# A change to a kernel

A Trainium2 kernel in raw Bass for eight cores. Each change is traced through the code before it is run; then its result is given, and at the end why.

## The inputs

From the reference program:

~~~python
D_MODEL = 1024
BATCH = 8
SEQ = 2048
DEPTH = 1
D_LRU = D_MODEL // 2
LRU_BLOCKS = 8
LRU_BW = D_LRU // LRU_BLOCKS
LRU_C = 8.0
CONV_WIDTH = 4
N_HEADS = 8
HEAD_DIM = 64
KV_GROUPS = 2
HEADS_PER_GROUP = N_HEADS // KV_GROUPS
D_ATT = N_HEADS * HEAD_DIM
D_KV = KV_GROUPS * HEAD_DIM
CMP_LEN = 32
CMP_STRIDE = 16
CMP_HID = 256
SEL_BLOCK = 64
SEL_TOPK = 8
WINDOW = 512
Q_BLOCK = 128
N_BRANCH = 3
FORCED_SCORE = 1.0e4
EPS = 1e-6
NEG = -1e30
SPLIT_SIZES = (D_LRU, D_LRU, D_ATT, D_KV, D_KV, D_KV, D_KV, D_KV, D_KV, D_ATT, N_HEADS * N_BRANCH)
D_IN = 2 * D_LRU + 2 * D_ATT + 6 * D_KV + N_HEADS * N_BRANCH
D_CAT = D_LRU + D_ATT
def setup_inputs(seed: int = 0) -> dict:
    key = jax.random.key(seed)
    ks = jax.random.split(key, 24)
    def nrm(k, shape, scale):
        return jax.random.normal(k, shape, jnp.float32) * scale
    a0 = jax.random.uniform(ks[9], (DEPTH, D_LRU), jnp.float32, 0.9, 0.999)
    return {
        "x": nrm(ks[0], (BATCH, SEQ, D_MODEL), 1.0),
        "norm_g": 1.0 + nrm(ks[1], (DEPTH, D_MODEL), 0.02),
        "w_in": nrm(ks[2], (DEPTH, D_MODEL, D_IN), D_MODEL ** -0.5),
        "conv_w": nrm(ks[3], (DEPTH, CONV_WIDTH, D_LRU), CONV_WIDTH ** -0.5),
        "conv_b": nrm(ks[4], (DEPTH, D_LRU), 0.01),
        "lru_wa": nrm(ks[5], (DEPTH, LRU_BLOCKS, LRU_BW, LRU_BW), LRU_BW ** -0.5),
        "lru_ba": nrm(ks[6], (DEPTH, D_LRU), 0.01),
        "lru_wi": nrm(ks[7], (DEPTH, LRU_BLOCKS, LRU_BW, LRU_BW), LRU_BW ** -0.5),
        "lru_bi": nrm(ks[8], (DEPTH, D_LRU), 0.01),
        "lru_lambda": jnp.log(a0) - jnp.log1p(-a0),
        "q_norm_g": 1.0 + nrm(ks[10], (DEPTH, HEAD_DIM), 0.02),
        "kc_norm_g": 1.0 + nrm(ks[11], (DEPTH, HEAD_DIM), 0.02),
        "ks_norm_g": 1.0 + nrm(ks[12], (DEPTH, HEAD_DIM), 0.02),
        "kw_norm_g": 1.0 + nrm(ks[13], (DEPTH, HEAD_DIM), 0.02),
        "cmp_pos": nrm(ks[14], (DEPTH, CMP_LEN, HEAD_DIM), 0.1),
        "cmp_k_w1": nrm(ks[15], (DEPTH, CMP_LEN * HEAD_DIM, CMP_HID), (CMP_LEN * HEAD_DIM) ** -0.5),
        "cmp_k_w2": nrm(ks[16], (DEPTH, CMP_HID, HEAD_DIM), CMP_HID ** -0.5),
        "cmp_v_w1": nrm(ks[17], (DEPTH, CMP_LEN * HEAD_DIM, CMP_HID), (CMP_LEN * HEAD_DIM) ** -0.5),
        "cmp_v_w2": nrm(ks[18], (DEPTH, CMP_HID, HEAD_DIM), CMP_HID ** -0.5),
        "w_out": nrm(ks[19], (DEPTH, D_CAT, D_MODEL), D_CAT ** -0.5),
    }
~~~

## The kernel

This version passes the check below. Parts that the changes do not touch are left out, as marked.

~~~python
import numpy as np
import ml_dtypes
from contextlib import ExitStack
import concourse.bass as bass
import concourse.mybir as mybir
from concourse.bass_utils import run_bass_kernel_spmd
F32 = mybir.dt.float32
BF16 = mybir.dt.bfloat16
AF = mybir.ActivationFunctionType
ALU = mybir.AluOpType
S = 2048
D = 1024
DIN = 2840
NEGM = -240000.0
EPS = 1e-6
BF = ml_dtypes.bfloat16
def slopes():
    return [2.0 ** (-(h + 1)) for h in range(8)]
def host_consts():
    c = {}
    ident = np.eye(128, dtype=np.float32)
    blockones = np.kron(np.eye(2), np.ones((64, 64))).astype(np.float32)
    ones = np.ones((128, 128), np.float32)
    c["cb"] = np.concatenate([ident, blockones, ones], axis=1).astype(BF)
    cs = np.arange(127) * 16
    ce = cs + 32
    ss = np.arange(32) * 64
    se = ss + 64
    ov = np.clip(np.minimum(ce[:, None], se[None, :]) - np.maximum(cs[:, None], ss[None, :]), 0, None) / 32.0
    vck = np.zeros((128, 2, 97), np.float32)
    vck[:127, :, 64] = 1.0
    vck[:127, :, 65:] = ov[:, None, :]
    c["vck"] = vck.reshape(128, 194).astype(BF)
    k = np.arange(S)
    krs = np.zeros((64, S), np.float32)
    krs[0] = 1.0
    krs[1] = k % 128
    krs[2] = k // 128
    krs[3] = 1.0
    krs[32:] = k[None, :] // 64 == np.arange(32)[:, None]
    c["krs"] = krs.astype(BF)
    n = np.arange(254) % 127
    krc = np.zeros((20, 254), np.float32)
    krc[0] = 1.0
    krc[1] = 16.0 * (n % 8) + 31.0
    krc[2] = n // 8
    krc[3] = 1.0
    krc[4:] = n[None, :] // 8 == np.arange(16)[:, None]
    c["krc"] = krc.astype(BF)
    qrows = np.zeros((2, 32, 16, 4, 128), np.float32)
    for h, sl in enumerate(slopes()):
        g, j = h // 4, h % 4
        qrows[g, 0, :, j, :] = -8.0 * sl * np.arange(128)
        qrows[g, 1, :, j, :] = 8.0 * sl
        qrows[g, 2, :, j, :] = 8.0 * sl * 128.0
        qrows[g, 3, :, j, :] = -8.0 * sl * 128.0 * np.arange(16)[:, None]
        for m_ in range(16):
            qrows[g, 4 + m_, :m_, j, :] = NEGM
    c["qrows"] = qrows.reshape(2, 32, 4 * S).astype(BF)
    A = np.zeros((128, 16, 32), np.float32)
    Bm = np.zeros((128, 16, 32), np.float32)
    for tt in range(16):
        tpos = tt * 128 + np.arange(128)
        cur = (tpos // 64)[:, None]
        m = np.arange(32)[None, :]
        forced = (m == 0) | (m == cur) | (m == cur - 1)
        A[:, tt, :] = np.where(forced, 0.0, np.where(m <= cur, 1.0, 0.0))
        Bm[:, tt, :] = np.where(forced, 1.0e4, np.where(m <= cur, 0.0, -1.0))
    c["cf"] = np.concatenate([A.reshape(128, 512), Bm.reshape(128, 512)], axis=1).astype(np.float32)
    return c
CF_A, CF_B = 0, 512
CF_W = 1024
V_G, V_CW, V_CB, V_BA, V_BI, V_LAM, V_GQ, V_GKS, V_GKW, V_GKC, V_CV = 0, 8, 24, 28, 32, 36, 40, 41, 42, 43, 44
V_W = 46
class Sig:
    def __init__(self, nc, es, name, step=1):
        self.sem = es.enter_context(nc.semaphore(name))
        self.step = step
    def to(self, n):
        return self.sem, n * self.step
def proj_jobs():
    jobs = []
    for tg in range(4):
        jobs += [("x", c, tg) for c in range(4)]
        if tg:
            jobs += [("ks", 0, tg - 1), ("kw", 0, tg - 1)]
        if tg == 2:
            jobs += [("kc", kv, t_) for t_ in (0, 1) for kv in (0, 1)] + [("tv", i, 0) for i in range(4)]
        if tg == 3:
            jobs += [("kc", kv, t_) for t_ in (2, 3) for kv in (0, 1)] + [("tv", i, 0) for i in range(4, 8)]
    jobs += [("ks", 0, 3), ("kw", 0, 3)] + [("tv", i, 0) for i in range(8, 16)]
    jobs += [("z", c, tg) for tg in range(4) for c in range(4)]
    jobs += [("q", p, tg) for tg in (3, 0, 1, 2) for p in range(4)]
    jobs += [("tz", i, 0) for i in range(16)]
    return jobs
def tensor_order():
    o = [("SQ", 0, kc) for kc in range(8)]
    for tg in range(4):
        last = tg == 3
        gates = [("GA", c, tg) for c in range(4)]
        sq = [] if last else [("SQ", tg + 1, kc) for kc in range(8)]
        if tg == 0:
            o += [("MM", "x", 0, 0), ("MM", "x", 1, 0)] + sq[0:2] + [("MM", "x", 2, 0)] + sq[2:4] + [("MM", "x", 3, 0)] + sq[4:8] + gates
            continue
        o += [("MM", "x", c, tg) for c in range(4)]
        o += [("MM", "ks", 0, tg - 1), ("MM", "kw", 0, tg - 1), ("NS", "ks", 0, tg - 1), ("NS", "kw", 0, tg - 1)] + sq
        if tg == 1:
            o += gates
        else:
            for n, (kv, t_) in enumerate([(kv, t_) for t_ in (2 * tg - 4, 2 * tg - 3) for kv in (0, 1)]):
                o += [("MM", "kc", kv, t_), gates[n]]
            o += [("MM", "tv", 4 * (tg - 2) + i, 0) for i in range(4)]
    o += [("MM", "ks", 0, 3), ("MM", "kw", 0, 3), ("NS", "ks", 0, 3), ("NS", "kw", 0, 3)]
    o += [("MM", "tv", i, 0) for i in range(8, 16)]
    o += [("MM", "z", c, tg) for tg in range(4) for c in range(4)]
    o += [("C0",), ("C1",), ("C2",)]
    qs = [(p, tg) for tg in (3, 0, 1, 2) for p in range(4)]
    for n, (p, tg) in enumerate(qs):
        o.append(("MM", "q", p, tg))
        if n == 1:
            o.append(("C3",))
        if n >= 2:
            o.append(("NS", "q") + qs[n - 2])
        if n == 5:
            o.append(("C4",))
    o += [("MM", "tz", 0, 0), ("NS", "q") + qs[14], ("MM", "tz", 1, 0), ("NS", "q") + qs[15]]
    o += [("MM", "tz", i, 0) for i in range(2, 16)]
    return o
def scalar_order():
    o = [("SQ", 0, kc) for kc in range(8)] + [("RS", 0), ("CC",)]
    sq = [("SQ", 1, kc) for kc in range(8)]
    o += [("BA", 0, 0), ("BA", 1, 0)] + sq[0:2] + [("BA", 2, 0)] + sq[2:4] + [("BA", 3, 0)] + sq[4:8] + [("RS", 1)]
    o += [("SI", c, 0) for c in range(4)]
    for tg in range(1, 5):
        p = tg - 1
        if tg < 4:
            o += [("EA", 0, p), ("EA", 1, p), ("BA", 0, tg), ("EA", 2, p), ("EA", 3, p), ("BA", 1, tg), ("LN", 0, p), ("BA", 2, tg), ("LN", 1, p),
                  ("BA", 3, tg), ("LN", 2, p), ("LN", 3, p)]
        else:
            o += [("EA", c, p) for c in range(4)] + [("LN", c, p) for c in range(4)]
        o += [("NS", "ks", 0, p), ("NS", "kw", 0, p), ("NR", "ks", 0, p), ("NR", "kw", 0, p)]
        if tg < 3:
            o += [("SQ", tg + 1, kc) for kc in range(8)] + [("RS", tg + 1)]
        if tg == 1:
            o += [("SI", c, tg) for c in range(4)]
        elif tg < 4:
            for c, (kv, t_) in enumerate([(kv, t_) for t_ in (2 * tg - 4, 2 * tg - 3) for kv in (0, 1)]):
                o += [("KC", kv, t_), ("SI", c, tg)]
    o += [("ZS", c, tg) for tg in range(4) for c in range(4)] + [("C1",), ("C2",), ("C3",)]
    qs = [(p, tg) for tg in (3, 0, 1, 2) for p in range(4)]
    for n in range(18):
        if n < 16:
            o.append(("NS", "q") + qs[n])
        if n >= 2:
            o.append(("NR", "q") + qs[n - 2])
        if n == 5:
            o.append(("C4",))
    o += [("TZ", i) for i in range(16)]
    return o
def vector_order():
    o = [("XB", 0)] + [("CV", c, 0) for c in range(4)] + [("XB", 1)]
    for tg in range(1, 5):
        p = tg - 1
        o += [("A2", c, p) for c in range(4)]
        if tg < 4:
            o += [("CV", 0, tg), ("CV", 1, tg), ("SC", 0, p), ("CV", 2, tg), ("SC", 1, p), ("CV", 3, tg), ("SC", 2, p), ("SC", 3, p)]
        else:
            o += [("SC", c, p) for c in range(4)]
        o += [("NR", "ks", 0, p), ("NR", "kw", 0, p)]
        if tg < 3:
            o.append(("XB", tg + 1))
        if tg in (2, 3):
            o += [("KC", kv, t_) for t_ in (2 * tg - 4, 2 * tg - 3) for kv in (0, 1)]
            o += [("TV", 4 * (tg - 2) + i) for i in range(4)]
    o += [("TV", i) for i in range(8, 16)] + [("C0",)]
    qs = [(p, tg) for tg in (3, 0, 1, 2) for p in range(4)]
    for n in range(2, 18):
        o.append(("NR", "q") + qs[n - 2])
        if n == 5:
            o.append(("C4",))
    return o
def gpsimd_order():
    o = [("W", 0), ("XC", 0, 0), ("W", 3)] + [("XC", c, 0) for c in range(1, 4)] + [("IX", c, 0) for c in range(4)]
    for tg in range(1, 5):
        for c in range(4):
            if tg < 4:
                o.append(("XC", c, tg))
            o.append(("U", c, tg - 1))
        if tg == 1:
            o += [("W", 5), ("W", 1)]
        if tg < 4:
            o += [("IX", c, tg) for c in range(4)]
        if tg == 3:
            o.append(("W", 2))
    o += [("W1",), ("W", 4)]
    o += [("ZM", c, tg) for tg in range(4) for c in range(4)]
    return o
LAG = 4
N_PT = 6
N_T = 7
QORDER = [15, 0, 14, 1, 13, 2, 12, 3, 11, 4, 10, 5, 9, 6, 8, 7]
def attn_units():
    units, grp = [], 0
    seq = [("c", 0), ("c", 1), ("w", 0), ("s", 0)]
    for r in range(1, 16):
        seq.append(("w", r))
        if r + 1 < 16:
            seq.append(("c", r + 1))
        seq.append(("s", r))
    for kind, pos in seq:
        i = QORDER[pos]
        if kind == "c":
            mine = [dict(kt=0, mask="cmp")]
        elif kind == "w":
            mine = [dict(kt=kt, mask="atri" if kt == i - 4 else "diag" if kt == i else None) for kt in range(max(0, i - 4), i + 1)]
        else:
            mine = [dict(kt=kt, mask="diag" if kt == i else None) for kt in range(i + 1)]
        grp += 1
        for k, u in enumerate(mine):
            u.update(kind=kind, i=i, pos=pos, grp=grp, first=(k == 0), last=(k == len(mine) - 1), idx=len(units))
            units.append(u)
    return units
def attn_slots(units):
    slots, due, fill = [], {}, []
    n_units = len(units)
    def at(t, *items):
        due.setdefault(t, []).extend(items)
    ready, freed = set(), set()
    owner = {u["grp"]: (u["pos"], u["kind"]) for u in units}
    t = s_n = pv_n = om_from = 0
    while pv_n < n_units or due or fill:
        for item in sorted(due.pop(t, []), key=lambda e: e[0] != "TK"):
            if item[0] == "OMS":
                fill += [("OM", item[1], h, kc) for h in range(2) for kc in range(8)]
            else:
                slots.append(item)
                if item[0] == "ST":
                    ready.add(item[1])
                elif item[0] == "ADD":
                    freed.add((item[1], "cws"[item[2]]))
        u = units[s_n] if s_n < n_units and s_n - pv_n <= LAG else None
        held = u is None or (u["kind"] == "s" and u["first"] and u["pos"] not in ready)
        if not held:
            slots.append(("S", u))
            slots.append(("E", u))
            if u["mask"]:
                slots.append(("M", u))
            s_n += 1
        pv = units[pv_n] if pv_n < n_units and (pv_n < s_n - LAG or (held and pv_n < s_n)) else None
        if pv and pv["last"] and pv["grp"] > N_T and owner[pv["grp"] - N_T] not in freed:
            pv = None
        for k in range(4 if pv is None or pv["first"] else 1):
            if fill and t >= om_from:
                om = fill.pop(0)
                slots.append(om)
                if om[3] == 7:
                    slots.append(("OE", om[1], om[2]))
                    om_from = t + 3
                    if om[2] == 1 and om[1] + 2 < 16:
                        at(t + 4, ("XL", om[1] + 2))
        if pv:
            pv_n += 1
            slots.append(("PV", pv))
            if pv["last"]:
                slots.append(("NV", pv))
                p = pv["pos"]
                if pv["kind"] == "c":
                    at(t + 1, ("TK", p))
                    at(t + 4, ("ST", p))
                elif pv["kind"] == "w":
                    at(t + 1, ("ADD", p, 0))
                else:
                    at(t + 1, ("ADD", p, 1))
                    at(t + 2, ("ADD", p, 2))
                    at(t + 5, ("TR", p))
                    at(t + 7, ("OMS", p))
        t += 1
    return slots
def build():
    nc = bass.Bass("TRN2", target_bir_lowering=False)
    es = ExitStack()
    with es:
        def din(name, shape, dt=F32):
            return nc.dram_tensor(name, list(shape), dt, kind="ExternalInput").ap()
        xT = din("xT", [D, S])
        xn = din("xn", [S, D])
        w_in = din("w_in", [D, DIN])
        w_out = din("w_out", [D, D])
# ... lines 289 to 302 left out
        y = nc.dram_tensor("y", [S, D], F32, kind="ExternalOutput").ap()
        def sb(name, shape, dt):
            return es.enter_context(nc.sbuf_tensor(name, list(shape), dt))
# ... lines 306 to 312 left out
        SG = sb("SG", [128, 16 * 24], F32)
# ... lines 314 to 327 left out
        TB = sb("TB", [128, 2240], BF16)
        PSA = es.enter_context(nc.psum_tensor("ps", [128, 4096], F32))
        PS = [PSA[:, i * 512:(i + 1) * 512] for i in range(8)]
# ... lines 331 to 336 left out
        Y = [A1[:, i * 2048:(i + 1) * 2048] for i in range(4)]
        Yhead = A1[:, 0:8192].rearrange("p (c g t) -> p c g t", c=4, g=4)[:, :, 1:4, 0:3]
        XC = [scr[:, 1024 + k * 512:1536 + k * 512] for k in range(4)]
        IT = [T0[:, k * 512:(k + 1) * 512] for k in range(2)]
        RT = [catT[:, 4 * S + k * 1024:4 * S + (k + 1) * 1024].bitcast(F32) for k in range(4)]
        MT = [catT[:, 6 * S + k * 1024:6 * S + (k + 1) * 1024].bitcast(F32) for k in range(4)]
# ... lines 343 to 355 left out
        WBUF = {0: (0, 1), 3: (1, 1), 1: (2, 1), 5: (3, 1), 2: (0, 2), 4: (1, 2)}
        WCOL = {"x": 0, "z": 1, "q": 2, "kc": 3, "ks": 3, "kw": 3, "tz": 4, "tv": 5}
# ... lines 358 to 360 left out
        SQC = scr[0:64, 2048:2302]
        KCR = T0[0:64, 0:254]
        w_outb = A2[:, 0:8192].rearrange("p (kc c) -> p kc c", kc=8)
        PT = [A2[:, 8192 + r * 1024:8192 + (r + 1) * 1024] for r in range(N_PT)]
        TR = [A3[:, k * 512:(k + 1) * 512] for k in range(N_T)]
# ... lines 366 to 368 left out
        SB = [PSA[:, 0:1024], PSA[:, 1024:2048]]
        OB = PSA[:, 2048:3072]
        OBc = OB.rearrange("p (g x) -> p g x", g=2)[:, :, 0:388].rearrange("p g (j c) -> p g j c", j=4)
        OBv = OB.rearrange("p (g x) -> p g x", g=2)[:, :, 0:260].rearrange("p g (j c) -> p g j c", j=4)
        PP = PS[6]
        MB = PS[7]
# ... lines 375 to 382 left out
        LO, HI = slice(0, 64), slice(64, 128)
        def tgs(tg):
            return slice(tg * 512, (tg + 1) * 512)
        jobs = proj_jobs()
        pj_at = {j: n + 1 for n, j in enumerate(jobs)}
        units = attn_units()
        aslots = attn_slots(units)
        n_units = len(units)
        NORMS = [("ks", 0, tg) if k == 0 else ("kw", 0, tg) for tg in range(4) for k in range(2)]
        NORMS += [("q", p, tg) for tg in (3, 0, 1, 2) for p in range(4)]
        norm_at = {j: n + 1 for n, j in enumerate(NORMS)}
        sq_at = {}
        for o in tensor_order():
            if o[0] in ("SQ", "NS"):
                sq_at[o[1:]] = len(sq_at) + 1
        def m_of(c, tg):
            return 4 * tg + c + 1
        def z_of(c, tg):
            return 4 * tg + c + 1
        def conv_of(m):
            return 3 * m if m <= 4 else 4 * m - 4
        def norm_bank(m):
            return 6 if m <= 8 else 4 + m % 2
        def norm_t2(m):
            return T2[:, 512:1024] if m <= 8 else T2[:, (m % 2) * 512:(m % 2 + 1) * 512]
        def sig(name, step=1):
            return Sig(nc, es, name, step)
# ... lines 410 to 463 left out
        a_vc = sig("a_vc")
        a_nln = sig("a_nln")
        a_nrs = sig("a_nrs")
        v_nm = sig("v_nm")
        v_tv = sig("v_tv")
        a_sz = sig("a_sz")
# ... lines 470 to 485 left out
        v_oe = sig("v_oe")
        ev_of = {(u["pos"], u["kind"]): u["grp"] for u in units}
        mk_at = {}
        for u in units:
            if u["mask"]:
                mk_at[u["idx"]] = len(mk_at) + 1
        sel_at = {s[1]: k + 1 for k, s in enumerate([s for s in aslots if s[0] == "ST"])}
        tr_at = {s[1]: k + 1 for k, s in enumerate([s for s in aslots if s[0] == "TR"])}
        ad_at = {s[1:]: k + 1 for k, s in enumerate([s for s in aslots if s[0] == "ADD"])}
        oe_at = {s[1:]: k + 1 for k, s in enumerate([s for s in aslots if s[0] == "OE"])}
        BRANCH = {"c": 0, "s": 1, "w": 2}
        def t_of(pos, kind):
            return TR[(ev_of[(pos, kind)] - 1) % N_T]
        def t_free(n):
            pos, kind = [k for k, v in ev_of.items() if v == n - N_T][0]
            return g_ad.to(ad_at[(pos, "cws".index(kind))])
        def tensor_program(pe):
            pe.wait_ge(*d_c.to(1))
            seen_w, seen_x = set(), 0
            for o in tensor_order():
                if o[0] == "SQ":
                    tg, kc = o[1:]
                    n = sq_at[(tg, kc)]
                    if kc == 0 and tg:
                        pe.wait_ge(*a_rs.to(2 * tg - 1))
                    pe.matmul(PS[7], ones, T1[:, (n % 2) * 512:(n % 2 + 1) * 512], start=(kc == 0), stop=(kc == 7))._wait_ge(*a_sq.to(n)).then_inc(p_sq.sem, 1)
                elif o[0] == "MM":
                    kind, i, tg = o[1:]
                    gi = WCOL[kind]
                    b, fill = WBUF[gi]
                    if gi not in seen_w:
                        seen_w.add(gi)
                        pe.wait_ge(*d_w[b].to(fill))
                    need = 8 * (i // 4 + 1) if kind in ("tv", "tz") else 8 * (tg + 1)
                    if need > seen_x:
                        seen_x = need
                        pe.wait_ge(*v_xb.to(need))
                    n = pj_at[o[1:]]
                    if n > 4:
                        pk, pi, ptg = jobs[n - 5]
                        if pk == "x":
                            pe.wait_ge(*v_cv.to(conv_of(m_of(pi, ptg))))
                        elif pk == "z":
                            pe.wait_ge(*a_zs.to(z_of(pi, ptg)))
                        elif pk == "kc":
                            pe.wait_ge(*v_kc2.to(2 * (2 * ptg + pi) + 2))
                            pe.wait_ge(*a_kc2.to(2 * (2 * ptg + pi) + 2))
                        elif pk == "tz":
                            pe.wait_ge(*a_sz.to(pi + 1))
                        elif pk == "tv":
                            pe.wait_ge(*v_tv.to(2 * pi + 2))
                        else:
                            pe.wait_ge(*v_nm.to(norm_at[(pk, pi, ptg)]))
                    bank = PS[(n - 1) % 4]
                    if kind in ("tv", "tz"):
                        cols = 280 if kind == "tv" else 512
                        wv = wst[b][:, 0:8 * cols].rearrange("p (kc c) -> p kc c", kc=8)
                        for kc in range(8):
                            mm = pe.matmul(bank[:, 0:cols], xb[kc][:, i * 128:(i + 1) * 128], wv[:, kc, :], start=(kc == 0), stop=(kc == 7))
                    else:
                        off = {"x": i * 128, "z": i * 128, "q": i * 128, "kc": i * 128, "ks": 256, "kw": 384}[kind]
                        wv = wst[b].rearrange("p (kc c) -> p kc c", kc=8)
                        for kc in range(8):
                            mm = pe.matmul(bank, wv[:, kc, off:off + 128], xb[kc][:, tgs(tg)], start=(kc == 0), stop=(kc == 7))
                    mm.then_inc(p_pj.sem, 1)
                elif o[0] == "GA":
                    c, tg = o[1:]
                    m = m_of(c, tg)
                    if m == 1:
                        pe.wait_ge(*d_cp.to(1))
                    else:
                        pe.wait_ge(*a_ga.to(m - 1))
                    pe.matmul(PS[4], wab[:, c * 128:(c + 1) * 128], XC[m % 4], start=True, stop=True)._wait_ge(*g_xc.to(m)).then_inc(p_ga.sem, 1)
                    if m > 1:
                        pe.wait_ge(*a_gi.to(m - 1))
                    pe.matmul(PS[5], wib[:, c * 128:(c + 1) * 128], XC[m % 4], start=True, stop=True).then_inc(p_gi.sem, 1)
                elif o[0] == "NS":
                    m, n = norm_at[o[1:]], sq_at[o[1:]]
                    if m in (9, 10):
                        pe.wait_ge(*a_gi.to(16))
                        pe.wait_ge(*a_hid.to(4))
                    elif m > 10:
                        pe.wait_ge(*a_nln.to(m - 2))
                    elif m > 1:
                        pe.wait_ge(*a_nln.to(m - 1))
                    pe.matmul(PS[norm_bank(m)], blockones, T1[:, (n % 2) * 512:(n % 2 + 1) * 512], start=True, stop=True)._wait_ge(*a_sq.to(n)).then_inc(p_sq.sem, 1)
                elif o[0] == "C0":
                    pe.wait_ge(*d_w1.to(1))
                    pe.wait_ge(*a_rs.to(7))
                    for kv in range(2):
                        for half in range(2):
                            for c in range(16):
                                mm = pe.matmul(PS[7][:, 400 + kv * 2 + half:401 + kv * 2 + half], w1_[kv][:, c, half * 128:(half + 1) * 128],
                                               posb[:, c:c + 1], start=(c == 0), stop=(c == 15))
                    mm.then_inc(p_bp.sem, 1)
                elif o[0] in ("C1", "C2"):
                    kv = 0 if o[0] == "C1" else 1
                    if kv == 0:
                        pe.wait_ge(*a_nln.to(8))
                        pe.wait_ge(*v_kc2.to(16))
                        pe.wait_ge(*a_kc2.to(16))
                    else:
                        pe.wait_ge(*a_gi.to(16))
                    hid = PS[6 - kv]
                    for g in range(2):
                        for half in range(2):
                            o0 = (half * 2 + g) * 127
                            for c in range(16):
                                mm = pe.matmul(hid[:, o0:o0 + 127], w1_[kv][:, c, half * 128:(half + 1) * 128],
                                               KB2[kv][g][:, c % 8, c // 8:c // 8 + 127], start=(c == 0), stop=(c == 15))
                    mm.then_inc(p_hid.sem, 1)
                elif o[0] == "C3":
                    pe.wait_ge(*v_bp.to(1))
                    pe.wait_ge(*a_hid.to(2))
                    for g in range(2):
                        for half in range(2):
                            mm = pe.matmul(PS[7][0:64, g * 127:(g + 1) * 127], w2_[0][:, half, :],
                                           hidT[:, half * 254 + g * 127:half * 254 + (g + 1) * 127], start=(half == 0), stop=(half == 1))
                    mm.then_inc(p_kc2.sem, 1)
                    pe.wait_ge(*a_hid.to(4))
                    for g in range(2):
                        for half in range(2):
                            mm = pe.matmul(PS[6][0:127, 256 + g * 64:256 + (g + 1) * 64],
                                           hidT[:, 508 + half * 254 + g * 127:508 + half * 254 + (g + 1) * 127], w2_[1][:, half, :],
                                           start=(half == 0), stop=(half == 1))
                    mm.then_inc(p_vc2.sem, 1)
                elif o[0] == "C4":
                    pe.wait_ge(*a_vc.to(1))
                    pe.matmul(PS[6][0:64, 0:254], blockones[0:64, 0:64], SQC, start=True, stop=True)._wait_ge(*a_kcs.to(1)).then_inc(p_kcn.sem, 1)
            pe.wait_ge(*a_sz.to(16))
            pe.wait_ge(*a_nln.to(24))
            pe.wait_ge(*a_kcr.to(1))
            pe.wait_ge(*d_qe.to(1))
            pe.wait_ge(*d_ke.to(1))
            pe.wait_ge(*d_kx.to(1))
            pe.wait_ge(*d_kcr.to(1))
            pe.wait_ge(*v_kc.to(1))
            pe.wait_ge(*a_vc.to(1))
            pe.wait_ge(*v_tv.to(32))
            seen_q = set()
            mb_free = v_kc.to(1)
            om_n = 0
            for s in aslots:
                if s[0] == "S":
                    u = s[1]
                    i, kt, kind = u["i"], u["kt"], u["kind"]
                    bank = SB[u["idx"] % 2]
                    qc = slice(i * 512, (i + 1) * 512)
                    if i // 4 not in seen_q:
                        seen_q.add(i // 4)
                        pe.wait_ge(*d_qx[i // 4].to(1))
                    if kind == "s" and u["first"]:
                        pe.wait_ge(*v_selc.to(2 * sel_at[u["pos"]]))
                    if u["idx"] >= 2:
                        pe.wait_ge(*a_e.to(u["idx"] - 1))
                    for g in range(2):
                        o = bank[:, g * 512:(g + 1) * 512]
                        if kind == "c":
                            mm = pe.matmul(o[0:127, :], Kc[0:84, g * 127:(g + 1) * 127], Qg[g][0:84, qc], start=True, stop=True)
                        elif kind == "w":
                            mm = pe.matmul(o, Kt[2 + g][0:68, kt * 128:(kt + 1) * 128], Qg[g][0:68, qc], start=True, stop=True)
                        else:
                            mm = pe.matmul(o, Kt[g][:, kt * 128:(kt + 1) * 128], Qg[g][:, qc], start=True, stop=True)
                    mm.then_inc(p_s.sem, 1)
                elif s[0] == "PV":
                    u = s[1]
                    P = PT[u["idx"] % N_PT]
                    if u["first"] and u["grp"] > 1:
                        pe.wait_ge(*v_ob.to(u["grp"] - 1))
                    if u["mask"]:
                        pe.wait_ge(*g_mk.to(mk_at[u["idx"]]))
                    else:
                        pe.wait_ge(*a_e.to(u["idx"] + 1))
                    for g in range(2):
                        for j in range(4):
                            c0 = (g * 4 + j) * 128
                            if u["kind"] == "c":
                                mm = pe.matmul(OB[:, g * 512 + j * 97:g * 512 + (j + 1) * 97], P[0:127, c0:c0 + 128],
                                               vctok[0:127, g * 97:(g + 1) * 97], start=(j == 0), stop=True, skip_group_check=True)
                            else:
                                mm = pe.matmul(OB[:, g * 512 + j * 65:g * 512 + (j + 1) * 65], P[:, c0:c0 + 128],
                                               vtok_v[:, 0 if u["kind"] == "s" else 1, u["kt"], g, :], start=(u["first"] and j == 0), stop=u["last"],
                                               skip_group_check=True)
                    if u["last"]:
                        mm.then_inc(p_pv.sem, 1)
                elif s[0] == "ST":
                    n = sel_at[s[1]]
                    pe.wait_ge(*mb_free)
                    pe.wait_ge(*v_sel.to(2 * n))
                    pe.transpose(MBt, selt[:, (n % 2) * 128:(n % 2 + 1) * 128], ident).then_inc(p_selT.sem, 1)
                    mb_free = v_selc.to(2 * n)
                elif s[0] == "TR":
                    pos = s[1]
                    pe.wait_ge(*mb_free)
                    pe.wait_ge(*g_ad.to(ad_at[(pos, 2)]))
                    for c in range(4):
                        mm = pe.transpose(MBc[:, c * 128:(c + 1) * 128], cattm[pos % 2][:, c * 128:(c + 1) * 128], ident)
                    mm.then_inc(p_tr.sem, 1)
                    mb_free = v_tr.to(pos + 1)
                elif s[0] == "OM":
                    pos, h, kc = s[1:]
                    i = QORDER[pos]
                    if kc == 0:
                        if om_n == 0:
                            pe.wait_ge(*d_wo.to(1))
                        else:
                            pe.wait_ge(*v_oe.to(om_n))
                        om_n += 1
                    if kc == 4 and h == 0:
                        pe.wait_ge(*v_tr.to(pos + 1))
                    if kc < 4:
                        lhs = catT[:, kc * S + i * 128:kc * S + (i + 1) * 128]
                    else:
                        lhs = catn[pos % 3][:, (kc - 4) * 128:(kc - 3) * 128]
                    mm = pe.matmul(PP, lhs, w_outb[:, kc, h * 512:(h + 1) * 512], start=(kc == 0), stop=(kc == 7))
                    if kc == 7:
                        mm.then_inc(p_om.sem, 1)
        def scalar_program(act):
            for o in scalar_order():
                if o[0] == "SQ":
                    tg, kc = o[1:]
                    n = sq_at[(tg, kc)]
                    act.wait_ge(*d_x[tg % 2][kc].to(tg // 2 + 1))
                    if n > 2:
                        act.wait_ge(*p_sq.to(n - 2))
                    act.activation(T1[:, (n % 2) * 512:(n % 2 + 1) * 512], Xs[tg % 2][kc], AF.Square).then_inc(a_sq.sem, 1)
                elif o[0] == "RS":
                    tg = o[1]
                    if tg == 0:
                        act.wait_ge(*d_v.to(1))
                    else:
                        act.wait_ge(*v_xb.to(8 * tg))
                    act.activation(rstd, PS[7], AF.Ln, bias=eps_ap, scale=1.0 / D)._wait_ge(*p_sq.to(sq_at[(tg, 7)])).then_inc(a_rs.sem, 1)
                    act.activation(rstd, rstd, AF.Exp, scale=-0.5)._wait_ge(*a_rs.to(2 * tg + 1)).then_inc(a_rs.sem, 1)
                elif o[0] == "CC":
                    act.activation(small[:, 0:4], vt[:, V_LAM:V_LAM + 4], AF.Exp, scale=-1.0).then_inc(a_cc.sem, 1)
                    act.activation(small[:, 0:4], small[:, 0:4], AF.Ln, bias=one_ap, scale=1.0)._wait_ge(*a_cc.to(1)).then_inc(a_cc.sem, 1)
                elif o[0] == "BA":
                    c, tg = o[1:]
                    j = 3 if tg else 0
                    act.activation(Y[c][:, tg * 512 + j:(tg + 1) * 512], PS[(pj_at[("x", c, tg)] - 1) % 4][:, j:512], AF.Identity,
                                   bias=vt[:, V_CB + c:V_CB + c + 1], scale=vt[:, V_CW + c * 4 + 3:V_CW + c * 4 + 4])._wait_ge(
                        *p_pj.to(pj_at[("x", c, tg)])).then_inc(a_ba.sem, 1)
                elif o[0] == "SI":
                    c, tg = o[1:]
                    m = m_of(c, tg)
                    if m > 4:
                        act.wait_ge(*v_sc.to(m - 4))
                    act.activation(RT[c], PS[4], AF.Sigmoid, bias=vt[:, V_BA + c:V_BA + c + 1], scale=1.0)._wait_ge(*p_ga.to(m)).then_inc(a_ga.sem, 1)
                    if m > 2:
                        act.wait_ge(*g_ix.to(m - 2))
                    act.activation(IT[m % 2], PS[5], AF.Sigmoid, bias=vt[:, V_BI + c:V_BI + c + 1], scale=1.0)._wait_ge(*p_gi.to(m)).then_inc(a_gi.sem, 1)
                elif o[0] == "EA":
                    c, tg = o[1:]
                    m = m_of(c, tg)
                    if m == 1:
                        act.wait_ge(*v_cc.to(1))
                    act.activation(RT[c], RT[c], AF.Exp, scale=small[:, c:c + 1])._wait_ge(*a_ga.to(m)).then_inc(a_ea.sem, 1)
                elif o[0] == "LN":
                    c, tg = o[1:]
                    m = m_of(c, tg)
                    act.activation(MT[c], MT[c], AF.Ln, bias=one_ap, scale=-1.0)._wait_ge(*v_a2.to(m)).then_inc(a_ln.sem, 1)
                    act.activation(MT[c], MT[c], AF.Exp, scale=0.5)._wait_ge(*a_ln.to(m)).then_inc(a_mul.sem, 1)
                elif o[0] == "KC":
# ... lines 750 to 754 left out
                    for l in range(2):
                        act.activation(KB2[kv][1][l * 64:(l + 1) * 64, :, tg * 32:(tg + 1) * 32], src[:, l], AF.Copy).then_inc(a_kc2.sem, 1)
                elif o[0] == "NS":
                    n = sq_at[o[1:]]
                    act.wait_ge(*p_pj.to(pj_at[o[1:]]))
                    act.activation(T1[:, (n % 2) * 512:(n % 2 + 1) * 512], PS[(pj_at[o[1:]] - 1) % 4], AF.Square)._wait_ge(*p_sq.to(n - 2)).then_inc(a_sq.sem, 1)
                elif o[0] == "NR":
                    m, n = norm_at[o[1:]], sq_at[o[1:]]
                    t2 = norm_t2(m)
                    if m > 10:
                        act.wait_ge(*v_nm.to(m - 2))
                    elif m > 8:
                        act.wait_ge(*v_nm.to(8))
                        act.wait_ge(*v_xb.to(32))
                    elif m > 1:
                        act.wait_ge(*v_nm.to(m - 1))
                    act.activation(t2, PS[norm_bank(m)], AF.Ln, bias=eps_ap, scale=1.0 / 64)._wait_ge(*p_sq.to(n)).then_inc(a_nln.sem, 1)
                    act.activation(t2, t2, AF.Exp, scale=-0.5)._wait_ge(*a_nln.to(m)).then_inc(a_nrs.sem, 1)
                elif o[0] == "ZS":
                    c, tg = o[1:]
                    m, n = z_of(c, tg), pj_at[("z", c, tg)]
                    act.wait_ge(*(g_zm.to(m - 2) if m > 2 else g_ix.to(16)))
                    act.activation(IT[m % 2], PS[(n - 1) % 4], AF.Silu)._wait_ge(*p_pj.to(n)).then_inc(a_zs.sem, 1)
                elif o[0] in ("C1", "C2"):
                    kv = 0 if o[0] == "C1" else 1
                    act.wait_ge(*p_hid.to(kv + 1))
                    act.wait_ge(*v_bp.to(1))
                    for half in range(2):
                        act.activation(hidT[:, kv * 508 + half * 254:kv * 508 + (half + 1) * 254], PS[6 - kv][:, half * 254:(half + 1) * 254],
                                       AF.Silu, bias=small[:, 4 + kv * 2 + half:5 + kv * 2 + half], scale=1.0).then_inc(a_hid.sem, 1)
                elif o[0] == "C3":
                    act.wait_ge(*d_cf.to(1))
                    act.activation(SQC, PS[7][0:64, 0:254], AF.Square)._wait_ge(*p_kc2.to(1)).then_inc(a_kcs.sem, 1)
                    act.activation(vctok[0:127, :].rearrange("p (g x) -> p g x", g=2)[:, :, 0:64],
                                   PS[6][0:127, 256:384].rearrange("p (g d) -> p g d", g=2), AF.Copy)._wait_ge(*p_vc2.to(1)).then_inc(a_vc.sem, 1)
                elif o[0] == "C4":
                    act.wait_ge(*g_zm.to(16))
                    act.activation(KCR, PS[6][0:64, 0:254], AF.Ln, bias=eps_ap[0:64, :], scale=1.0 / 64)._wait_ge(*p_kcn.to(1)).then_inc(a_kcr.sem, 1)
                    act.activation(KCR, KCR, AF.Exp, scale=-0.5)._wait_ge(*a_kcr.to(1)).then_inc(a_kcr.sem, 1)
                elif o[0] == "TZ":
                    i = o[1]
                    n = pj_at[("tz", i, 0)]
                    if i == 0:
                        act.wait_ge(*p_hid.to(2))
# ... lines 799 to 805 left out
        def vector_program(dve):
            dve.wait_ge(*d_v.to(1))
            dve.tensor_copy(Yhead, vt[:, V_CB:V_CB + 4].unsqueeze(2).unsqueeze(3).to_broadcast([128, 4, 3, 3])).then_inc(v_y0.sem, 1)
            for o in vector_order():
# ... lines 810 to 816 left out
                elif o[0] == "CV":
                    c, tg = o[1:]
                    m = m_of(c, tg)
                    P = PS[(pj_at[("x", c, tg)] - 1) % 4]
                    lo, hi = tg * 512, (tg + 1) * 512
                    n = conv_of(m - 1)
                    def cw(k):
                        return vt[:, V_CW + c * 4 + k:V_CW + c * 4 + k + 1]
# ... lines 825 to 858 left out
                elif o[0] == "TV":
                    i = o[1]
                    n = pj_at[("tv", i, 0)]
                    P = PS[(n - 1) % 4]
# ... lines 863 to 867 left out
                elif o[0] == "NR":
# ... lines 869 to 873 left out
                    if kind == "q":
# ... lines 875 to 877 left out
                        dve.scalar_tensor_tensor(qd, P.rearrange("p (a t) -> p a t", a=4), vt[:, gcol:gcol + 1],
                                                 t2.rearrange("p (a t) -> p a t", a=4), ALU.mult, ALU.mult).then_inc(v_nm.sem, 1)
                    else:
                        dve.scalar_tensor_tensor(Kt[0 if kind == "ks" else 2][:, tgs(tg)], P, vt[:, gcol:gcol + 1], t2, ALU.mult, ALU.mult).then_inc(v_nm.sem, 1)
                elif o[0] == "C0":
                    dve.tensor_copy(small_bp, PS[7][:, 400:404])._wait_ge(*p_bp.to(1)).then_inc(v_bp.sem, 1)
                elif o[0] == "C4":
# ... lines 885 to 887 left out
            for s in aslots:
                if s[0] == "NV":
                    u = s[1]
                    n, pos, kind, i = u["grp"], u["pos"], u["kind"], u["i"]
                    T = t_of(pos, kind).rearrange("p (g j d) -> p g j d", g=2, j=4)
                    O = OBc if kind == "c" else OBv
# ... lines 894 to 934 left out
                elif s[0] == "OE":
                    n = oe_at[s[1:]]
                    pos, h = s[1:]
                    X = xre[pos % 2][:, h * 512:(h + 1) * 512]
                    dve.wait_ge(*d_xre[pos % 2].to(pos // 2 + 1))
                    dve.tensor_tensor(X, X, PP, ALU.add)._wait_ge(*p_om.to(n)).then_inc(v_oe.sem, 1)
        def gpsimd_program(pool):
# ... lines 942 to 945 left out
            for o in gpsimd_order():
# ... lines 947 to 978 left out
                elif o[0] == "ZM":
# ... lines 980 to 982 left out
                    pool.tensor_tensor(catT[:, c * S + tg * 512:c * S + (tg + 1) * 512], Y[c][:, tgs(tg)], IT[m % 2], ALU.mult)._wait_ge(*a_zs.to(m)).then_inc(g_zm.sem, 1)
            pool.dma_start(out=w_outb, in_=w_out.rearrange("(kc p) c -> p kc c", p=128))._wait_ge(*p_pj.to(len(jobs))).then_inc(d_wo.sem, 16)
            for s in aslots:
                if s[0] == "M":
# ... lines 987 to 996 left out
                elif s[0] == "ADD":
                    pos, k = s[1:]
                    i = QORDER[pos]
                    if k == 0:
                        T = t_of(pos, "w")
                        pool.tensor_tensor(T, T, t_of(pos, "c"), ALU.add)._wait_ge(*v_ob.to(ev_of[(pos, "w")])).then_inc(g_ad.sem, 1)
                    elif k == 1:
                        T = t_of(pos, "s")
# ... lines 1005 to 1011 left out
        def sync_program(sp):
# ... lines 1013 to 1028 left out
            sp.dma_start(out=Kt[3][64:68, :], in_=krs_d[0:4, :]).then_inc(d_ke.sem, 16)
            sp.wait_ge(*v_nm.to(8))
            for b in (0, 2):
                sp.dma_start(out=Kt[b + 1][LO, :], in_=Kt[b][HI, :]).then_inc(d_km.sem, 16)
# ... lines 1033 to 1036 left out
            sp.dma_start(out=Qg[1][64:96, :], in_=qrows_d[1]).then_inc(d_qe.sem, 16)
            for n, tg in enumerate((3, 0, 1, 2)):
                qc = slice(tg * 2048, (tg + 1) * 2048)
                sp.wait_ge(*v_nm.to(8 + 4 * (n + 1)))
                sp.dma_start(out=Qg[1][LO, qc], in_=Qg[0][HI, qc]).then_inc(d_qm[tg].sem, 16)
                sp.wait_ge(*d_qm[tg].to(1))
                sp.dma_start(out=Qg[0][64:96, qc], in_=qrows_d[0][:, qc]).then_inc(d_qx[tg].sem, 16)
            sp.wait_ge(*p_vc2.to(1))
            def load_x(pos):
                i = QORDER[pos]
                if pos >= 2:
                    sp.wait_ge(*d_ost[pos % 2].to(pos // 2))
                sp.dma_start(out=xre[pos % 2], in_=xn[i * 128:(i + 1) * 128, :]).then_inc(d_xre[pos % 2].sem, 16)
# ... lines 1050 to 1066 left out
def prep_shared(inp):
# ... lines 1068 to 1081 left out
    for col, name in ((V_GQ, "q_norm_g"), (V_GKS, "ks_norm_g"), (V_GKW, "kw_norm_g"), (V_GKC, "kc_norm_g")):
        vec[:, col] = np.tile(inp[name][0], 2)
# ... lines 1084 to 1102 left out
def kernel(**inputs):
# ... lines 1104 to 1107 left out
    for b in range(8):
        mm = dict(shared)
        mm["xT"] = np.ascontiguousarray(inp["x"][b].T, dtype=np.float32)
        mm["xn"] = np.ascontiguousarray(inp["x"][b], dtype=np.float32)
        in_maps.append(mm)
    res = run_bass_kernel_spmd(nc, in_maps, core_ids=list(range(8)))
    out = np.stack([np.asarray(r["y"]) for r in res.results], axis=0)
    return out.astype(np.float32)
~~~

## The check

Each version is built for the chip and then run in the instruction-level simulator with its race detector on. The run must end, and the outputs must be finite and agree with the reference within bounds. A version can fail by a data race, a semaphore race, a deadlock, NaN or inf, wrong values, a read of memory that it has not written, or a refusal by the build. The simulator fills memory that was never written with NaN and refuses most reads of bytes that still belong to an earlier tile. The race detector takes semaphore waits and drains, with what follows from them, as order. Queue order serves between TensorE's matmuls and transposes, except in the row-tile case below; on another engine it does not order a compute instruction's write after an earlier compute instruction's read, whatever the distance. It also counts as data races, when nothing orders them, two engines on one PSUM bank and 32-partition quadrant, reads included; two matmuls from different row tiles of one tiling mode into one bank and quadrant; and two Pool instructions in which different Q7 cores both read or both write the same 16 partitions, the cores being counted from each operand's start partition. A wait on an engine's compute instruction covers its earlier compute instructions. Most reads of SBUF or PSUM bytes last written under another tensor's name are refused, padding included.

## Change 1, to the kernel above

~~~diff
--- before.py
+++ after.py
@@ -90,8 +90,8 @@
             jobs += [("kc", kv, t_) for t_ in (2, 3) for kv in (0, 1)] + [("tv", i, 0) for i in range(4, 8)]
     jobs += [("ks", 0, 3), ("kw", 0, 3)] + [("tv", i, 0) for i in range(8, 16)]
     jobs += [("z", c, tg) for tg in range(4) for c in range(4)]
+    jobs += [("tz", i, 0) for i in range(16)]
     jobs += [("q", p, tg) for tg in (3, 0, 1, 2) for p in range(4)]
-    jobs += [("tz", i, 0) for i in range(16)]
     return jobs
 def tensor_order():
     o = [("SQ", 0, kc) for kc in range(8)]
@@ -113,18 +113,16 @@
     o += [("MM", "ks", 0, 3), ("MM", "kw", 0, 3), ("NS", "ks", 0, 3), ("NS", "kw", 0, 3)]
     o += [("MM", "tv", i, 0) for i in range(8, 16)]
     o += [("MM", "z", c, tg) for tg in range(4) for c in range(4)]
-    o += [("C0",), ("C1",), ("C2",)]
+    o += [("C0",), ("C1",), ("C2",), ("MM", "tz", 0, 0), ("MM", "tz", 1, 0), ("C3",)]
+    o += [("MM", "tz", i, 0) for i in range(2, 16)]
     qs = [(p, tg) for tg in (3, 0, 1, 2) for p in range(4)]
-    for n, (p, tg) in enumerate(qs):
-        o.append(("MM", "q", p, tg))
-        if n == 1:
-            o.append(("C3",))
+    for n in range(18):
+        if n < 16:
+            o.append(("MM", "q") + qs[n])
         if n >= 2:
             o.append(("NS", "q") + qs[n - 2])
         if n == 5:
             o.append(("C4",))
-    o += [("MM", "tz", 0, 0), ("NS", "q") + qs[14], ("MM", "tz", 1, 0), ("NS", "q") + qs[15]]
-    o += [("MM", "tz", i, 0) for i in range(2, 16)]
     return o
 def scalar_order():
     o = [("SQ", 0, kc) for kc in range(8)] + [("RS", 0), ("CC",)]
@@ -146,7 +144,7 @@
         elif tg < 4:
             for c, (kv, t_) in enumerate([(kv, t_) for t_ in (2 * tg - 4, 2 * tg - 3) for kv in (0, 1)]):
                 o += [("KC", kv, t_), ("SI", c, tg)]
-    o += [("ZS", c, tg) for tg in range(4) for c in range(4)] + [("C1",), ("C2",), ("C3",)]
+    o += [("ZS", c, tg) for tg in range(4) for c in range(4)] + [("C1",), ("C2",)] + [("TZ", i) for i in range(16)] + [("C3",)]
     qs = [(p, tg) for tg in (3, 0, 1, 2) for p in range(4)]
     for n in range(18):
         if n < 16:
@@ -155,7 +153,6 @@
             o.append(("NR", "q") + qs[n - 2])
         if n == 5:
             o.append(("C4",))
-    o += [("TZ", i) for i in range(16)]
     return o
 def vector_order():
     o = [("XB", 0)] + [("CV", c, 0) for c in range(4)] + [("XB", 1)]
~~~

### Trace

1. The diff, hunk by hunk.
- `proj_jobs`: the sixteen `tz` jobs move before the sixteen `q` jobs. This renumbers `pj_at` and the `jobs[n - 5]` releases.
- `tensor_order`: `tz` 0 and 1 follow C2, then C3, `tz` 2 to 15, then one `q` loop with its NS and C4. Touches banks 0 to 7, `p_pj`, `p_kc2`, `p_vc2`, `p_sq`.
- `scalar_order`: the TZ block moves between C2 and C3. Touches `a_sz`, `a_kcs`, `a_vc`.
- The old trailing TZ block is removed from the end of `scalar_order`.

2. Numbering. x 16, ks/kw 8, kc 8 and tv 16 make 48, so z is 49 to 64, tz 65 to 80 and q 81 to 96. `tensor_order` emits them in that same sequence, so `p_pj` counts match `pj_at`. NS order is unchanged, so `sq_at` and `norm_at` keep their values (q is m = 9 to 24).

3. Bank release inside the projections. tz 0 (n = 65, bank 0) takes `jobs[60]`, z 13, and waits `a_zs`; tz 4 (n = 69) takes tz 0 and waits `a_sz` 1; tz 15 (n = 80) waits `a_sz` 12. q 0 (n = 81, bank 0) waits `a_sz` 13, and q 3 waits `a_sz` 16. q 4 (n = 85) waits `v_nm` 9, and q 15 (n = 96, bank 3) takes `jobs[91]`, q 11, and waits `v_nm` 20. Each projection's reuse of a bank is guarded.

4. Does the new order deadlock? ACT's TZ 0 waits `p_hid` 2, which C2 gives, and PE issues tz 0 without needing TZ. C3 on PE waits `a_hid` 4, given by ACT's C1 and C2, both ahead of TZ. tz 4 onward needs TZ 0 onward, and those are not behind ACT's C3. ACT's C3 then finds `p_kc2` and `p_vc2` already reachable. No cycle shows here.

5. The q loop. MM q 4 at trip n = 4 needs `v_nm` 9. NS q 0 is issued on PE at n = 2; ACT does NS q 2 and then NR q 0 at its trip 2, needing only `p_pj` of q 2. The middle trips repeat this. At n = 16 and 17 PE issues NS for q 14 and q 15, where m = 23 waits `a_nln` 21 and m = 24 waits `a_nln` 22, both reached by then. At n = 5, C4 waits `a_vc` 1 and `a_kcs` 1, from ACT's C3 before its own q loop. This closes too.

6. Banks 4 to 7. C1 writes bank 6 and C2 bank 5. C3's first part goes to bank 7 after `v_bp` 1, and its second part to bank 6 after `a_hid` 4, so both hidden banks have been read. NS m = 9 uses bank 5 and m = 10 bank 4, each after `pe.wait_ge(*a_gi.to(16))` and `a_hid` 4. C4 reuses bank 6 after `a_vc`. No conflict in the printed lines.

7. Weights and activations buffers. `WBUF` gives q fill 2 of buffer 0 and tz fill 2 of buffer 1; each first MM waits `d_w[b].to(fill)`. The load of w_outb waits `p_pj.to(len(jobs))`, still 96, hence after every projection's matmuls.

8. TZ's destination is in left-out lines. Whether it overlays what C3 or q still read cannot be settled from print, and nothing is concluded from it.

9. Who now protects banks 0 to 3 when attention starts? `SB = [PSA[:, 0:1024], PSA[:, 1024:2048]]` is exactly banks 0 to 3. Before the change the last occupants were tz 12 to 15, and `pe.wait_ge(*a_sz.to(16))` covered them; the q banks were covered because tz 0 to 3 waited `v_nm` of the last four q. After the change the last occupants are q 12 to 15, n = 93 to 96, banks 0, 1, 2, 3, m = 21, 22, 23, 24. `a_sz` 16 now covers older tenants only.

10. What do the other waits cover? `pe.wait_ge(*a_nln.to(24))` proves that ACT read norm bank 24 with its Ln. Before that Ln, ACT's NR executed `act.wait_ge(*v_nm.to(m - 2))`, which is `v_nm` 22. So banks 0 and 1 are free. The VectorE NR of m = 23 and 24, `dve.scalar_tensor_tensor(qd, P.rearrange(...), ..., t2...)`, still reads P in banks 2 and 3. For m = 24 it needs t2 from the Exp after that very Ln, so it cannot be implied by `a_nln` 24.

11. Do the first S units wait for more? Unit 0 is ("c", 0), i = 15: it waits `d_qx[3]`, behind `v_nm` 12, and writes banks 0 and 1. Unit 1 is ("c", 1), i = 0, `SB[1]`, banks 2 and 3. Its waits are `d_qx[0]`, which sync issues with n = 1 after `sp.wait_ge(*v_nm.to(8 + 4 * (n + 1)))`, that is `v_nm` 16. The `u["idx"] >= 2` wait does not apply. In slot t = 1 no PV intervenes, since LAG is 4.

12. Remaining start waits: `a_kcr` 1 comes from ACT's C4 at trip 5, `a_vc` 1 from ACT's C3 before its q loop, `d_qe` is issued before the sync q loop, `v_kc` 1 comes from VectorE's C4 at trip 5, `v_tv` 32 is earlier. `d_ke` is printed before the loop. The issue points of `d_kx` and `d_kcr` are not all printed. One issued on sync after the q loop's last `v_nm` wait would carry `v_nm` 24, and none of the printed lines shows that.

13. Consequence. Unit 1's matmuls write all 512 columns of banks 2 and 3 with no order against the VectorE reads of q 14 and q 15. The Trainium skill's PSUM page says a TensorE write and a VectorE access to one bank and quadrant must be separated by semaphore, and that the hardware does not arbitrate. Wrong q values for tg 2 could also follow, but the unordered pair is met first. It rests on missing order, not on timing.

14. Weighing. Job counts, releases and the ACT/PE cycle hold. The end-of-projection handover does not: `a_sz` 16 lost its meaning as the last-tenant wait, and nothing printed replaces it with `v_nm` 24. The hidden issue points of `d_kcr` and `d_kx`, and TZ's destination, leave some doubt. The forecast is a data race on PSUM banks 2 and 3 between the second S unit and the last two VectorE q norms.

Verdict before the run: it fails with a data race (chance of passing: 12 in 100).

### Result

The version failed with a data race.

~~~text
PsumBankConflict: PSUM bank conflict (core 0): PE WRITE(ps) and the earlier DVE READ(ps) both use PSUM bank 2, partitions 0-31, and nothing orders them: the earlier instruction is DVE instruction #199 and engine PE is only synchronized with DVE instructions through #198.
Prior Instruction I-5489 : DVE TensorScalarPtr out=[dt.bfloat16@A1_set+4352:[[24576, 128], [512, 4], [1, 128]]] in=[dt.float32@ps_set+1024:[[4096, 128], [1, 512]], dt.float32@vecs_set+40:[[46, 128], [1, 1]], dt.float32@T2_set+512:[[1024, 128], [1, 512]]] op0=AluOpType.mult reverse0=False op1=AluOpType.mult reverse1=False apply_transpose=False is_tensor_scalar_addr=False is_scalar_tensor_tensor=True is_tensor_tensor_scan=False negate_second_output=False  update:S[v_nm]++1
Current Instruction I-1294 :  PE Matmult out=[dt.float32@ps_set+1024:[[4096, 127], [1, 512]]] in=[dt.bfloat16@A1_set:[[24576, 84], [1, 512]], dt.bfloat16@Kc_set:[[254, 84], [1, 127]]] start_tensor_calc=True stop_tensor_calc=True tile_size=(128, 128) tile_position=(0, 0) 
~~~

## Trying a fix

Steps 9 to 11 and 13 found this fault. DVE #199 reads `ps_set+1024`, bank 2, with T2 at +512: norm m = 23, job n = 95. The PE matmul is unit 1, ordered only through #198. PE needs `v_nm` 24 before attention; this also covers bank 3.

~~~diff
--- before.py
+++ after.py
@@ -612,4 +612,5 @@
             pe.wait_ge(*a_sz.to(16))
             pe.wait_ge(*a_nln.to(24))
+            pe.wait_ge(*v_nm.to(24))
             pe.wait_ge(*a_kcr.to(1))
             pe.wait_ge(*d_qe.to(1))
~~~

`v_nm` reaches 24 only after the last q norm has read bank 3, so both reads precede unit 1. All 24 norms count on it, and none needs an attention matmul, so no deadlock should arise. Banks 4 to 7 keep their waits. What is left is the destination of TZ, now written before C3, and the left-out lines; a race there would likely have been met before unit 1. Chance of passing: 91 in 100.

The patched version passed the check.

The pass confirms that the missing order was the last q norms' reads, and clears the TZ destination, on which the forecast guessed from left-out lines; the patched version was not run on a chip. The wait cures the fault. It keeps the whole change but gives up a possible overlap: unit 0 writes banks 0 and 1, already free at `v_nm` 22, so the wait could stand just before unit 1 instead.

## Why change 1 failed

The deciding rule comes from the code's waits and the Trainium skill's PSUM page: accesses of two engines to one bank and quadrant collide when they come at the same time, and the hardware does not stall them, so a semaphore must order them. In the passing kernel tz 0 to 3 waited `v_nm` 21 to 24, and `a_sz` 16 covered tz. A chip is exposed whenever the two accesses overlap.

The trace in hindsight. Steps 9 to 11 decided it: the lost tenant wait, `a_nln` 24 worth only `v_nm` 22, and `d_qx[0]` worth `v_nm` 16.

Step 5 is false in "needing only `p_pj` of q 2": ACT's square of q 2 also waits `p_sq.to(n - 2)`, and NR q 0 waits `p_sq.to(n)`, `v_nm` 8 and `v_xb` 32. The conclusion stands: PE issues NS q 0 at its trip 2 needing ACT's square of q 0 but not that of q 2, and `v_nm` 8 and `v_xb` 32 come from VectorE before its q norms.

Steps 8 and 12 rested on left-out lines. The failing run settles the doubt of step 12: `d_kx` and `d_kcr` did not carry `v_nm` 23. The pass of the patched version clears the TZ destination in the simulator. Step 10's second read, m = 24 in bank 3, is covered there by `v_nm` 24.

To carry over. When jobs that share rotating PSUM banks are reordered, find the new last tenant of each bank and check that the next phase waits for that tenant's reader, directly or through other waits; a wait on a neighbouring step, such as the Ln of the same norm, may prove only an earlier reader done.
